# A change to a kernel

A Trainium2 kernel in Tile. Each change is traced through the code before it is run; then its result is given, and at the end why.

## The inputs

From the reference program:

~~~python
D_MODEL = 1024
BATCH = 1
SEQ = 256
DEPTH = 2
CHUNK = 64
WINDOW = 128
WIN_CHUNKS = WINDOW // CHUNK
BAND = (WIN_CHUNKS + 1) * CHUNK
HEAD_DIM = 64
ATTN_WIDTH = D_MODEL // 2
N_Q_HEADS = ATTN_WIDTH // HEAD_DIM
N_KV_HEADS = N_Q_HEADS // 4
KV_WIDTH = N_KV_HEADS * HEAD_DIM
LRU_WIDTH = D_MODEL
LRU_BLOCKS = 16
LRU_BLOCK = LRU_WIDTH // LRU_BLOCKS
CONV_WIDTH = 4
LRU_C = 8.0
N_MEM = 256
MEM_HEADS = 4
MEM_WIDTH = D_MODEL // 2
MEM_HEAD_DIM = MEM_WIDTH // MEM_HEADS
N_BRANCH = 3
D_FF = 11 * D_MODEL // 4
EPS = 1e-6
IN_WIDTH = ATTN_WIDTH + 2 * KV_WIDTH + 2 * LRU_WIDTH + MEM_WIDTH + N_BRANCH * D_MODEL
kernel_name = 'hybrid_swa_rglru_memory_macaron'
~~~

The reference program's inputs, by name, type and shape:

~~~text
x: float32 [1, 256, 1024]
mem: float32 [1, 256, 1024]
ffn1_norm: float32 [2, 1024]
ffn1_w_gate: float32 [2, 1024, 2816]
ffn1_w_up: float32 [2, 1024, 2816]
ffn1_w_down: float32 [2, 2816, 1024]
mix_norm: float32 [2, 1024]
w_in: float32 [2, 1024, 6400]
gate_bias: float32 [2, 3072]
attn_sinks: float32 [2, 8]
w_attn_out: float32 [2, 512, 1024]
conv_w: float32 [2, 4, 1024]
conv_b: float32 [2, 1024]
lru_wa: float32 [2, 16, 64, 64]
lru_ba: float32 [2, 1024]
lru_wx: float32 [2, 16, 64, 64]
lru_bx: float32 [2, 1024]
lru_lambda: float32 [2, 1024]
w_lru_out: float32 [2, 1024, 1024]
mem_norm: float32 [2, 1024]
w_mem_kv: float32 [2, 1024, 1024]
w_mem_out: float32 [2, 512, 1024]
w_out: float32 [2, 1024, 1024]
ffn2_norm: float32 [2, 1024]
ffn2_w_gate: float32 [2, 1024, 2816]
ffn2_w_up: float32 [2, 1024, 2816]
ffn2_w_down: float32 [2, 2816, 1024]
final_norm: float32 [1024]
~~~

## The kernel

This version passes the check below.

~~~python
import numpy as np
import concourse.bass as bass
import concourse.bacc as bacc
import concourse.tile as tile
from concourse import mybir
from concourse.bass_utils import run_bass_kernel_spmd
F32 = mybir.dt.float32
F32R = mybir.dt.float32r
I32 = mybir.dt.int32
AF = mybir.ActivationFunctionType
ALU = mybir.AluOpType
AX = mybir.AxisListType
D = 1024
S = 256
DEPTH = 2
KT = D // 128
D_FF = 2816
FT = D_FF // 128
N_MEM = 256
NQ = 8
HB = 8
EPS = 1e-6
BIG = 1e30
NBLK = 2 * 1728
NSLAB = NBLK // HB
WIN_SCALE = 0.125
MEM_SCALE = 128.0 ** -0.5
AHEAD = 3
LOAD_AHEAD = 5
C_Q, C_K, C_V, C_XR, C_YR, C_CQ, C_G = 0, 512, 640, 768, 1792, 2816, 3328
VEC8 = ("ffn1_norm", "mix_norm", "ffn2_norm", "mem_norm", "conv_b", "lru_ba", "lru_bx", "lru_lambda")
def vec_layout():
    off, n = {}, 0
    for l in range(DEPTH):
        for v in VEC8:
            off[v, l] = n
            n += 8
        off["gate_bias", l] = n
        n += 24
        off["conv_w", l] = n
        n += 32
        off["attn_sinks", l] = n
        n += 8
    off["final_norm", 0] = n
    n += 8
    return off, n
VOFF, NVEC = vec_layout()
def cols(c):
    return slice(c, c + 128)
class Halves:
    def __init__(self, t, nm, n=KT):
        self.slots = [t.big(nm, F32R, (128, 4, 2, 256)) for _ in range((n + 3) // 4)]
    def both(self, k):
        return self.slots[k // 4][:, k % 4, :, :].rearrange("p a n -> p (a n)")
    def hi(self, k, n=1):
        return self.part(k, n, 0)
    def lo(self, k, n=1):
        return self.part(k, n, 1)
    def part(self, k, n, i):
        s = self.slots[k // 4]
        return s[:, k % 4, i, :] if n == 1 else s[:, k % 4:k % 4 + n, i, :]
class Trunk:
    def __init__(self, tc, xT, memT, wpack, pk, const, outT):
        self.tc, self.nc = tc, tc.nc
        self.xT, self.memT, self.wpack, self.pkd, self.constd, self.outT = xT, memT, wpack, pk, const, outT
        self.order = []
        self.prepped = 0
        self.wtiles = {}
        self.dmaed = 0
        self.stages = {}
        self.now = 0
        self.tasks = []
        self.uid = 0
    def name(self, s):
        self.uid += 1
        return f"{s}_{self.uid}"
    def pools(self, ctx):
        tc = self.tc
        e = ctx.enter_context
        self.pc = e(tc.tile_pool(name="const", bufs=1))
        self.pbig = e(tc.tile_pool(name="big", bufs=14))
        self.ph4 = e(tc.tile_pool(name="h4", bufs=3))
        self.ps2 = e(tc.tile_pool(name="s2", bufs=4))
        self.ps1 = e(tc.tile_pool(name="s1", bufs=3))
        self.psm = e(tc.tile_pool(name="sm", bufs=2))
        self.pst = e(tc.tile_pool(name="stage", bufs=5))
        self.phl = e(tc.tile_pool(name="hl", bufs=5))
        self.pmm = e(tc.tile_pool(name="mm", bufs=3, space=bass.MemoryType.PSUM))
        self.patt = e(tc.tile_pool(name="att", bufs=2, space=bass.MemoryType.PSUM))
    def big(self, nm, dt=F32, shape=(128, 8, 256)):
        return self.pbig.tile(list(shape), dt, tag="big", name=self.name(nm))
    def h4(self, nm, dt=F32, shape=(128, 4, 256)):
        return self.ph4.tile(list(shape), dt, tag="h4", name=self.name(nm))
    def s2(self, nm, dt=F32, shape=(128, 2, 256)):
        return self.ps2.tile(list(shape), dt, tag="s2", name=self.name(nm))
    def s1(self, nm, dt=F32, shape=(128, 256)):
        return self.ps1.tile(list(shape), dt, tag="s1", name=self.name(nm))
    def sm(self, nm, shape=(128, 4)):
        return self.psm.tile(list(shape), F32, tag="sm_" + nm, name=self.name(nm))
    def mm(self, nm):
        return self.pmm.tile([128, 2, 2, 256], F32, tag="mm", name=self.name(nm))
    def att(self, nm):
        return self.patt.tile([128, 512], F32, tag="att", name=self.name(nm))
    def vec(self, v, l, i=None, n=8):
        o = VOFF[v, l]
        return self.pk[:, o:o + n] if i is None else self.pk[:, o + i:o + i + 1]
    def at(self, delay, fn, *a):
        self.uid += 1
        self.tasks.append((self.now + delay, self.uid, lambda: fn(*a)))
    def tick(self):
        self.now += 1
        while True:
            due = sorted(t for t in self.tasks if t[0] <= self.now)
            if not due:
                return
            self.tasks.remove(due[0])
            due[0][2]()
    def flush(self):
        self.now -= 1
        self.tick()
    def load(self, n=1):
        s = self.dmaed
        self.dmaed += 1
        st = self.pst.tile([128, HB * 128], F32, tag="stage", name=f"st_{s}")
        self.stages[s] = st
        for i in range(n):
            c = slice(i * HB * 128 // n, (i + 1) * HB * 128 // n)
            self.nc.sync.dma_start(st[:, c], self.wpack[s][:, c])
            yield
    def prep(self, n=1):
        nc = self.nc
        s = self.prepped
        self.prepped += 1
        while self.dmaed < min(s + LOAD_AHEAD, NSLAB):
            list(self.load())
        st = self.stages.pop(s)
        hi = self.phl.tile([128, HB * 128], F32R, tag="hi", name=f"whi_{s}")
        lo = self.phl.tile([128, HB * 128], F32R, tag="lo", name=f"wlo_{s}")
        self.wtiles[s] = (hi, lo)
        for i in range(n):
            c = slice(i * HB * 128 // n, (i + 1) * HB * 128 // n)
            nc.scalar.activation(hi[:, c], st[:, c], AF.Copy)
            nc.vector.tensor_tensor(lo[:, c], st[:, c], hi[:, c].bitcast(F32), op=ALU.subtract)
            yield
    def block(self, w, l, rows, cls, n=1):
        i = len(self.order)
        s, j = divmod(i, HB)
        if j == 0:
            while self.prepped <= min(s + AHEAD, NSLAB - 1):
                list(self.prep())
            self.tick()
        for m in range(n):
            self.order.append((w, l, rows, slice(cls.start + 128 * m, cls.start + 128 * m + 128) if n > 1 else cls))
        hi, lo = self.wtiles[s]
        c = slice(j * 128, (j + n) * 128)
        return hi[:, c], lo[:, c]
    def gemm(self, out, blocks, X, ks=None):
        n = len(blocks)
        both = out.rearrange("p a n -> p (a n)")
        for k in range(n) if ks is None else ks:
            hi, lo = self.block(*blocks[k])
            mm = self.nc.tensor.matmul
            mm(both, hi, X.both(k), start=(k == 0), stop=False)
            mm(out[:, 0, :], lo, X.hi(k), start=False, stop=(k == n - 1))
    def pair(self, nm, mk, X):
        ps = self.mm(nm)
        for m in range(2):
            self.gemm(ps[:, m, :, :], mk(m), X)
        return ps
    def singles(self, nm, mk, X):
        mm = self.nc.tensor.matmul
        for m in range(2):
            out = self.mm(nm)[:, 0, 0, :]
            blocks = mk(m)
            for k, b in enumerate(blocks):
                hi, lo = self.block(*b)
                mm(out, hi, X.hi(k), start=(k == 0), stop=False)
                mm(out, hi, X.lo(k), start=False, stop=False)
                mm(out, lo, X.hi(k), start=False, stop=(k == len(blocks) - 1))
            yield m, out
    def two_pairs(self, nm, mk0, mk1, X, start=False):
        ps = [self.mm(nm) for _ in range(2)]
        tiles = [(p[:, m, :, :], mk(m)) for p, mk in zip(ps, (mk0, mk1)) for m in range(2)]
        if start:
            for k in range(KT):
                for out, blocks in tiles:
                    self.gemm(out, blocks, X, [k])
            return ps
        for ks in (range(KT - 2), range(KT - 2, KT)):
            for out, blocks in tiles[:3]:
                self.gemm(out, blocks, X, ks)
        self.gemm(*tiles[3], X)
        return ps
    def join(self, dst, ps, then=None, late=False):
        self.nc.scalar.copy(dst, ps[:, :, 1, :])
        def add():
            self.nc.vector.tensor_tensor(dst, ps[:, :, 0, :], dst, op=ALU.add)
            if then:
                then()
        add() if late else self.at(1, add)
    def split(self, src, X, k, n, delay=None):
        hi = lambda: self.nc.scalar.activation(X.hi(k, n), src, AF.Copy)
        lo = lambda: self.nc.vector.tensor_tensor(X.lo(k, n), src, X.hi(k, n).bitcast(F32), op=ALU.subtract)
        if delay is None:
            hi()
            lo()
        else:
            self.at(delay, hi)
            self.at(delay + 1, lo)
    def rstd_a(self, parts, root=False):
        ps = self.att("stat")
        for t in range(2):
            for i, a in enumerate(parts):
                self.nc.tensor.matmul(ps[:, t:t + 1], a[:, 128 * t:128 * t + 128], self.ones[:, 0:1],
                                      start=(i == 0), stop=(i == len(parts) - 1))
        r, v, t = (self.sm(s, (128, 2)) for s in ("r", "v", "t"))
        V = self.nc.vector
        V.tensor_scalar(v, ps[:, 0:2], 1.0 / D, EPS, op0=ALU.mult, op1=ALU.add)
        if root:
            self.nc.scalar.activation(t, v, AF.Sqrt)
            V.reciprocal(r, t)
        else:
            V.tensor_scalar(t.bitcast(I32), v.bitcast(I32), 1, None, op0=ALU.logical_shift_right)
            V.tensor_scalar(r.bitcast(I32), t.bitcast(I32), -1, 0x5F3759DF, op0=ALU.mult, op1=ALU.add)
        for _ in range(1 if root else 3):
            V.tensor_tensor(t, r, r, op=ALU.mult)
            V.scalar_tensor_tensor(t, t, -0.5, v, op0=ALU.mult, op1=ALU.mult)
            V.scalar_tensor_tensor(r, t, 1.5, r, op0=ALU.add, op1=ALU.mult)
        return r
    def rstd_b(self, r, R=None):
        ps = self.att("rst")
        for t in range(2):
            self.nc.tensor.matmul(ps[:, 128 * t:128 * t + 128], r[:, t:t + 1].to_broadcast([128, 128]), self.ident,
                                  start=True, stop=True)
        if R is not None:
            self.nc.vector.tensor_copy(R, ps[:, 0:256])
        return ps[:, 0:256]
    class Norm:
        def __init__(self, t, vname, l, split=True):
            self.t, self.acc, self.R, self.v, self.l, self.waiting = t, None, None, vname, l, []
            self.xs, self.sq = None, []
            if split:
                self.xs = Halves(t, "xs")
        def hi_tiles(self, x, k0, n):
            for k in range(k0, k0 + n):
                self.t.nc.scalar.activation(self.xs.hi(k), x[:, k, :], AF.Copy, scale=self.t.vec(self.v, self.l, k))
        def lo_tiles(self, x, k0, n):
            for k in range(k0, k0 + n):
                self.t.nc.vector.scalar_tensor_tensor(
                    self.xs.lo(k), x[:, k, :], self.t.vec(self.v, self.l, k), self.xs.hi(k).bitcast(F32),
                    op0=ALU.mult, op1=ALU.subtract)
        def square(self, x, p):
            sq = self.t.s2("sq")
            self.sq.append(sq)
            self.t.nc.scalar.activation(sq, x[:, 2 * p:2 * p + 2, :], AF.Square)
        def add(self):
            t = self.t
            parts = [self.sq[0][:, m, :] for m in range(2)]
            self.sq.pop(0)
            if self.acc is None:
                self.acc = t.ps1.tile([128, 256], F32, tag="acc", name=t.name("acc"), bufs=1)
            else:
                parts = [self.acc] + parts
            a = parts[0]
            for b in parts[1:]:
                t.nc.vector.tensor_tensor(self.acc, a, b, op=ALU.add)
                a = self.acc
        def on_pair(self, x, p):
            t = self.t
            if self.xs is not None:
                t.at(1, self.hi_tiles, x, 2 * p, 2)
                t.at(1 if p == 2 else 2, self.lo_tiles, x, 2 * p, 2)
            t.at(1, self.square, x, p)
            t.at(3, self.add)
        def on_last(self, x, k):
            self.hi_tiles(x, k, 1)
            self.lo_tiles(x, k, 1)
            if k == KT - 1:
                self.t.at(1, self.square, x, 3)
                self.t.at(2, self.add)
        def then(self, a, b):
            self.t.at(a, self.a)
            self.t.at(b, self.b)
        def a(self):
            self.r = self.t.rstd_a([self.acc])
        def b(self):
            self.R = self.t.ps1.tile([128, 256], F32, tag="R", name=self.t.name("R"), bufs=2)
            self.t.rstd_b(self.r, self.R)
            self.R2 = self.R.unsqueeze(1).to_broadcast([128, 2, 256])
            for f in self.waiting:
                f()
        def when(self, f):
            if self.R is None:
                self.waiting.append(f)
            else:
                f()
    def start(self):
        nc = self.nc
        warm = self.sm("warm")
        nc.gpsimd.memset(warm, 1.0)
        nc.scalar.activation(warm, warm, AF.Silu)
        zero = self.s1("zero")
        nc.vector.memset(zero, 0.0)
        ps = self.att("warm")
        for _ in range(9):
            nc.tensor.matmul(ps[:, 0:128], zero[:, 0:128], zero[:, 128:256], start=True, stop=True)
        self.pk = self.pc.tile([128, NVEC], F32, name="pk")
        g = self.pk[:, 0:8]
        self.x = self.big("x")
        n0 = self.Norm(self, "ffn1_norm", 0)
        self.cst = self.pc.tile([128, 640], F32, name="cst")
        self.ones, self.ident, self.dist = self.cst[:, 0:128], self.cst[:, 128:256], self.cst[:, 256:640]
        ld = lambda p: nc.sync.dma_start(self.x[:, 2 * p:2 * p + 2, :], self.xT[:, 2 * p:2 * p + 2, :])
        ld(0)
        nc.scalar.dma_start(g, self.pkd[:, 0:8])
        for p in range(4):
            list(self.load(2))
            if p < 3:
                ld(p + 1)
        list(self.load())
        nc.sync.dma_start(self.cst, self.constd)
        nc.sync.dma_start(self.pk[:, 8:], self.pkd[:, 8:])
        for p in range(4):
            for k in (2 * p, 2 * p + 1):
                if k % 2:
                    nc.vector.tensor_scalar(n0.xs.hi(k), self.x[:, k, :], g[:, k:k + 1], None, op0=ALU.mult)
                else:
                    nc.scalar.activation(n0.xs.hi(k), self.x[:, k, :], AF.Copy, scale=g[:, k:k + 1])
            n0.lo_tiles(self.x, 2 * p, 2)
            list(self.prep(4 if p == 0 else 2))
        for p in range(4):
            self.at(1, n0.square, self.x, p)
            self.at(1 + p // 2, n0.add)
        n0.then(6, 8)
        return n0
    def lru_consts(self):
        nc, V = self.nc, self.nc.vector
        lc = self.pc.tile([128, 10, 8 * DEPTH], F32, name="lc")
        col = iter(range(10))
        t = lambda nm: lc[:, next(col), :]
        y, ab, z, s, s2, w, acc = (t(f"lc{i}") for i in range(7))
        self.cv, self.cvn, self.cv2 = t("cv"), t("cvn"), t("cv2")
        for l in range(DEPTH):
            V.tensor_scalar(y[:, 8 * l:8 * l + 8], self.vec("lru_lambda", l), -1.0, None, op0=ALU.mult)
        N = 9
        def step1():
            V.scalar_tensor_tensor(ab, y, -1.0, y, op0=ALU.mult, op1=ALU.max)
            nc.scalar.activation(z, ab, AF.Exp, scale=-1.0)
        def step2():
            V.tensor_scalar(s, z, 2.0, None, op0=ALU.add)
            V.reciprocal(w, s)
            V.tensor_tensor(s, z, w, op=ALU.mult)
            V.tensor_tensor(s2, s, s, op=ALU.mult)
            V.tensor_scalar(acc, s2, 1.0 / (2 * N + 1), 1.0 / (2 * N - 1), op0=ALU.mult, op1=ALU.add)
        def series(ks):
            for k in ks:
                V.tensor_tensor(acc, acc, s2, op=ALU.mult)
                V.tensor_scalar(acc, acc, 1.0 / (2 * k + 1), None, op0=ALU.add)
        def step3():
            V.tensor_tensor(acc, acc, s, op=ALU.mult)
            V.tensor_scalar(y, y, 0.0, None, op0=ALU.max)
            V.scalar_tensor_tensor(acc, acc, 2.0, y, op0=ALU.mult, op1=ALU.add)
            V.tensor_scalar(self.cv, acc, -8.0, None, op0=ALU.mult)
            V.tensor_scalar(self.cvn, acc, 8.0, None, op0=ALU.mult)
            V.tensor_scalar(self.cv2, acc, -16.0, None, op0=ALU.mult)
        step1()
        self.at(1, step2)
        self.at(3, series, range(N - 2, N - 5, -1))
        self.at(5, series, range(N - 5, N - 8, -1))
        self.at(7, series, range(N - 8, -1, -1))
        self.at(9, step3)
    def load_mem(self):
        self.mem = self.big("mem")
        self.nc.sync.dma_start(self.mem, self.memT)
    def mem_norm(self):
        n = self.Norm(self, "mem_norm", 0, split=False)
        self.load_mem()
        for p in range(4):
            self.at(5 + p, n.square, self.mem, p)
            self.at(6 + p, n.add)
        def b():
            self.Rm = self.pc.tile([128, 256], F32, name="Rm")
            self.rstd_b(n.r, self.Rm)
        self.at(11, n.a)
        self.at(14, b)
    def mem_split(self, l):
        m = self.mem
        n = self.Norm(self, "mem_norm", l)
        for p in range(4):
            mp = m[:, 2 * p:2 * p + 2, :]
            R2 = self.Rm.unsqueeze(1).to_broadcast([128, 2, 256])
            self.at(2 * p, lambda mp=mp: self.nc.vector.tensor_tensor(mp, mp, R2, op=ALU.mult))
            self.at(2 * p + 3, n.hi_tiles, m, 2 * p, 2)
            self.at(2 * p + 4, n.lo_tiles, m, 2 * p, 2)
        self.mn = n.xs
    def ffn(self, l, w, norm, nxt, last=False):
        nc, V = self.nc, self.nc.vector
        h = Halves(self, "h", FT)
        kb = lambda nm, fp: (lambda m: [(f"{w}_{nm}", l, cols(128 * k), cols(128 * (2 * fp + m))) for k in range(KT)])
        def gate(pg):
            g = self.s2("g")
            def rest():
                V.tensor_tensor(g, g, norm.R2, op=ALU.mult)
                self.at(1, lambda: nc.scalar.activation(g, g, AF.Silu))
            self.join(g, pg, lambda: norm.when(rest))
            return g
        def up(pu, g, fp):
            u = self.s2("u")
            if fp == FT // 2 - 1:
                self.join(u, pu, late=True)
                V.tensor_tensor(u, u, g, op=ALU.mult)
                self.at(1, self.split, u, h, 2 * fp, 2)
                return
            def rest():
                self.at(2, lambda: V.tensor_tensor(u, u, g, op=ALU.mult))
                self.split(u, h, 2 * fp, 2, delay=3)
            self.join(u, pu, lambda: norm.when(rest))
        for fp in range(FT // 2):
            if fp == 0:
                pg, pu = self.two_pairs("pgu", kb("w_gate", fp), kb("w_up", fp), norm.xs, start=not self.order)
                g = gate(pg)
            else:
                g = gate(self.pair("pg", kb("w_gate", fp), norm.xs))
                pu = self.pair("pu", kb("w_up", fp), norm.xs)
            up(pu, g, fp)
        n = self.Norm(self, *nxt)
        down = lambda mp: (lambda m: [(f"{w}_w_down", l, cols(128 * f), cols(128 * (2 * mp + m))) for f in range(FT)])
        if last:
            return self.finish(n, norm, down, h)
        for mp in range(4):
            self.half_step(mp, self.pair("pd", down(mp), h), norm, n)
        return n
    def half_step(self, p, ps, norm, n, then=None):
        V = self.nc.vector
        xp = self.x[:, 2 * p:2 * p + 2, :]
        d = self.s2("d")
        self.nc.scalar.copy(d, ps[:, :, 1, :])
        def add():
            V.tensor_tensor(d, ps[:, :, 0, :], d, op=ALU.add)
            V.scalar_tensor_tensor(d, d, 0.5, norm.R2, op0=ALU.mult, op1=ALU.mult)
            if p == 3:
                for m in range(2):
                    V.tensor_tensor(xp[:, m, :], xp[:, m, :], d[:, m, :], op=ALU.add)
                    n.on_last(self.x, 6 + m)
                return
            V.tensor_tensor(xp, xp, d, op=ALU.add)
            n.on_pair(self.x, p)
            if then:
                then(p)
        if p == 3:
            add()
        else:
            self.at(1, add)
    def half_single(self, k, ps, norm):
        V = self.nc.vector
        d = self.s1("d")
        V.scalar_tensor_tensor(d, ps, 0.5, norm.R, op0=ALU.mult, op1=ALU.mult)
        V.tensor_tensor(self.x[:, k, :], self.x[:, k, :], d, op=ALU.add)
    def finish(self, n, norm, down, h):
        nc, V, A, G = self.nc, self.nc.vector, self.nc.scalar, self.nc.gpsimd
        x = self.x
        g = lambda k: self.vec("final_norm", 0, k)
        xg = self.big("xg")
        def gain(p):
            for k in (2 * p, 2 * p + 1):
                A.activation(xg[:, k, :], x[:, k, :], AF.Copy, scale=g(k))
        for mp in range(3):
            self.half_step(mp, self.pair("pd", down(mp), h), norm, n, lambda p: self.at(1, gain, p))
        warm = self.sm("warm")
        A.activation(warm, self.ident[:, 0:4], AF.Sqrt)
        sq = self.s2("sq")
        for m, ps in self.singles("pd", down(3), h):
            xk = x[:, 6 + m, :]
            self.half_single(6 + m, ps, norm)
            V.tensor_tensor(sq[:, m, :], xk, xk, op=ALU.mult)
            if m == 0:
                V.tensor_tensor(n.acc, n.acc, sq[:, 0, :], op=ALU.add)
            A.activation(xg[:, 6 + m, :], xk, AF.Copy, scale=g(6 + m))
        while self.tasks:
            self.tick()
        R = self.rstd_b(self.rstd_a([n.acc, sq[:, 1, :]], root=True)).unsqueeze(1).to_broadcast([128, 2, 256])
        for p in range(4):
            xp = xg[:, 2 * p:2 * p + 2, :]
            V.tensor_tensor(xp, xp, R, op=ALU.mult)
            (nc.sync, nc.scalar)[p % 2].dma_start(self.outT[:, 2 * p:2 * p + 2, :], xp)
    def mem_kv(self, l):
        nc = self.nc
        assert len(self.order) % 4 == 0
        self.mkv = self.big("mkv")
        kT = self.mkv[:, 0:4, :]
        v = self.mkv[:, 4:8, :].rearrange("p (t a) n -> p t (a n)", t=2)
        for p in range(2):
            ps = self.pair("mk", lambda m: [("w_mem_kv", l, cols(128 * k), cols(128 * (2 * p + m)))
                                            for k in range(KT)], self.mn)
            self.join(kT[:, 2 * p:2 * p + 2, :], ps)
        ps = self.mm("mv").rearrange("p t a n -> p t (a n)")
        for k in range(KT):
            hi, lo = self.block("w_mem_kv", l, cols(128 * k), cols(512), n=4)
            for t in range(2):
                xh, xl = (a[:, 128 * t:128 * t + 128] for a in (self.mn.hi(k), self.mn.lo(k)))
                nc.tensor.matmul(ps[:, t, :], xh, hi, start=(k == 0), stop=False)
                nc.tensor.matmul(ps[:, t, :], xh, lo, start=False, stop=False)
                nc.tensor.matmul(ps[:, t, :], xl, hi, start=False, stop=(k == KT - 1))
        for t in range(2):
            nc.scalar.copy(v[:, t, :], ps[:, t, :])
        self.mk, self.mv = kT, v
    def mix(self, l, norm, nxt):
        nc, V, A, G = self.nc, self.nc.vector, self.nc.scalar, self.nc.gpsimd
        w = lambda base, p: (lambda m: [("w_in", l, cols(128 * k), cols(base + 128 * (2 * p + m))) for k in range(KT)])
        sl = lambda p: slice(2 * p, 2 * p + 2)
        xr, xc = self.big("xr"), self.big("xc")
        xcs = Halves(self, "xcs")
        def project(dst, ps):
            mult = lambda: V.tensor_tensor(dst, dst, norm.R2, op=ALU.mult)
            self.join(dst, ps, lambda: norm.when(mult))
        def conv(p, ps):
            project(xr[:, sl(p), :], ps)
            xq = slice(2 * p, 2 * p + 2)
            tap = lambda c, i: self.vec("conv_w", l, 8 * i + c)
            def first():
                for c in (2 * p, 2 * p + 1):
                    A.activation(xc[:, c, :], xr[:, c, :], AF.Identity, scale=tap(c, 3), bias=self.vec("conv_b", l, c))
            def others(c):
                for d in (1, 2, 3):
                    V.scalar_tensor_tensor(xc[:, c, d:], xr[:, c, :256 - d], tap(c, 3 - d), xc[:, c, d:],
                                           op0=ALU.mult, op1=ALU.add)
            self.at(3, first)
            self.at(4, others, 2 * p)
            self.at(5, others, 2 * p + 1)
            self.split(xc[:, xq, :], xcs, 2 * p, 2, delay=6)
        for p in range(4):
            conv(p, self.pair("pxr", w(C_XR, p), norm.xs))
        gi, r = self.big("gi"), self.big("r")
        def lru_gates(p):
            ps = self.mm("lg")
            for i, nm in enumerate(("lru_wa", "lru_wx")):
                for m in range(2):
                    c = 2 * p + m
                    hi, lo = self.block(nm, l, None, ("bd", c))
                    mm = nc.tensor.matmul
                    mm(ps[:, i, m, :], hi, xcs.hi(c), start=True, stop=False)
                    mm(ps[:, i, m, :], hi, xcs.lo(c), start=False, stop=False)
                    mm(ps[:, i, m, :], lo, xcs.hi(c), start=False, stop=True)
            for m in range(2):
                c = 2 * p + m
                A.activation(r[:, c, :], ps[:, 0, m, :], AF.Sigmoid, bias=self.vec("lru_ba", l, c))
                A.activation(gi[:, c, :], ps[:, 1, m, :], AF.Sigmoid, bias=self.vec("lru_bx", l, c))
            V.tensor_tensor(gi[:, sl(p), :], gi[:, sl(p), :], xc[:, sl(p), :], op=ALU.mult)
        kv = self.ps2.tile([128, 2, 256], F32, tag="kv", name=self.name("kv"), bufs=1)
        ps = self.pair("pkv", w(C_K, 0), norm.xs)
        project(kv, ps)
        vt = self.ps1.tile([128, 2, 128], F32, tag="vt", name=self.name("vt"), bufs=1)
        def v_transpose():
            ps = self.att("pvt")
            for t in range(2):
                nc.tensor.transpose(ps[:, 128 * t:128 * t + 128], kv[:, 1, 128 * t:128 * t + 128], self.ident)
            A.copy(vt.rearrange("p a n -> p (a n)"), ps[:, 0:256])
        self.at(4, v_transpose)
        qcq = self.big("qcq")
        for p in range(4):
            if p < 2:
                ps = self.pair("pq", lambda m: [("w_in", l, cols(128 * k), ("q", 2 * p + m)) for k in range(KT)], norm.xs)
            else:
                ps = self.pair("pcq", w(C_CQ, p - 2), norm.xs)
            project(qcq[:, sl(p), :], ps)
            lru_gates(p)
        a, ms = self.big("a"), self.big("ms")
        def decay(c):
            cv = lambda t: t[:, 8 * l + c:8 * l + c + 1]
            e2, nth = self.s1("e2"), self.s1("nth")
            A.activation(e2, r[:, c, :], AF.Exp, scale=cv(self.cv2))
            A.activation(nth, r[:, c, :], AF.Tanh, scale=cv(self.cvn))
            A.activation(a[:, c, :], r[:, c, :], AF.Exp, scale=cv(self.cv))
            V.scalar_tensor_tensor(ms[:, c, :], e2, 1.0, nth, op0=ALU.add, op1=ALU.mult)
            if c % 4 == 3:
                V.tensor_scalar(ms[:, c - 3:c + 1, :], ms[:, c - 3:c + 1, :], 0.0, None, op0=ALU.max)
        out = {}
        self.attention_tasks(l, kv, vt, qcq, out)
        for c in range(KT):
            self.at(1 + c, decay, c)
        T_LRU = 21
        yr = self.big("yr")
        hv = lambda q: slice(4 * q, 4 * q + 4)
        def root(q):
            h = hv(q)
            A.activation(ms[:, h, :], ms[:, h, :], AF.Sqrt)
        def drive(q):
            h = hv(q)
            V.memset(ms[:, h, 0:1], 1.0)
            V.tensor_tensor(ms[:, h, :], ms[:, h, :], gi[:, h, :], op=ALU.mult)
        def scan(c):
            V.tensor_tensor_scan(gi[:, c, :], a[:, c, :], ms[:, c, :], 0.0, op0=ALU.mult, op1=ALU.add)
        def gelu(q):
            A.activation(yr[:, hv(q), :], yr[:, hv(q), :], AF.Gelu_apprx_tanh)
        def gated(q):
            h = hv(q)
            if q == 0:
                out["R"] = Halves(self, "R")
            V.tensor_tensor(yr[:, h, :], yr[:, h, :], gi[:, h, :], op=ALU.mult)
            self.split(yr[:, h, :], out["R"], 4 * q, 4, delay=1)
        t0 = T_LRU
        for q in range(2):
            self.at(t0 + q, root, q)
            self.at(t0 + 2 + q, gelu, q)
            self.at(t0 + 2 + 4 * q, drive, q)
            for i in range(4):
                self.at(t0 + 3 + 4 * q + i // 2, scan, 4 * q + i)
            self.at(t0 + 5 + 4 * q, gated, q)
        for p in range(4):
            ps = self.pair("pyr", w(C_YR, p), norm.xs)
            project(yr[:, sl(p), :], ps)
        gates = []
        def sig(g, p):
            for c in (2 * p, 2 * p + 1):
                A.activation(gates[g][:, c, :], gates[g][:, c, :], AF.Sigmoid, bias=self.vec("gate_bias", l, 8 * g + c))
        for i in range(12):
            if i < 8:
                self.at(t0 + 4 + i, sig, i // 4, i % 4)
        for g in range(3):
            gt = self.big(f"g{g}")
            gates.append(gt)
            for p in range(4):
                ps = self.pair("pgt", w(C_G + 1024 * g, p), norm.xs)
                project(gt[:, sl(p), :], ps)
                if g == 2:
                    self.at(3, sig, g, p)
        xm = Halves(self, "m")
        while any(k not in out for k in "ACR"):
            self.tick()
        for p in range(4):
            acc = None
            for nm, gt, X, n in (("w_attn_out", gates[0], out["A"], 4), ("w_mem_out", gates[2], out["C"], 4),
                                 ("w_lru_out", gates[1], out["R"], KT)):
                rows = (lambda k: ("q", k)) if nm == "w_attn_out" else (lambda k: cols(128 * k))
                mk = lambda m: [(nm, l, rows(k), cols(128 * (2 * p + m))) for k in range(n)]
                t = self.s2("gated")
                if p == 3 and gt is gates[1]:
                    ps = self.pair("pbr", mk, X)
                    A.copy(t, ps[:, :, 1, :])
                    for m in range(2):
                        tm = t[:, m, :]
                        V.tensor_tensor(tm, ps[:, m, 0, :], tm, op=ALU.add)
                        V.tensor_tensor(tm, tm, gt[:, 6 + m, :], op=ALU.mult)
                        V.tensor_tensor(tm, tm, acc[:, m, :], op=ALU.add)
                        self.split(tm, xm, 6 + m, 1)
                    continue
                def gated(t=t, gt=gt, acc=acc, p=p):
                    V.tensor_tensor(t, t, gt[:, sl(p), :], op=ALU.mult)
                    if acc is not None:
                        V.tensor_tensor(t, t, acc, op=ALU.add)
                self.join(t, self.pair("pbr", mk, X), gated)
                acc = t
            if p < 3:
                self.split(acc, xm, 2 * p, 2, delay=2)
        n = self.Norm(self, *nxt)
        wo = lambda p: (lambda m: [("w_out", l, cols(128 * k), cols(128 * (2 * p + m))) for k in range(KT)])
        def add(p, ps):
            xp = self.x[:, sl(p), :]
            if p == 3:
                for m in range(2):
                    for i in range(2):
                        V.tensor_tensor(xp[:, m, :], ps[:, m, i, :], xp[:, m, :], op=ALU.add)
                    n.on_last(self.x, 6 + m)
                return
            for i in range(2):
                V.tensor_tensor(xp, ps[:, :, i, :], xp, op=ALU.add)
            n.on_pair(self.x, p)
        for p, ps in enumerate(self.two_pairs("pwo", wo(0), wo(1), xm)):
            add(p, ps)
        for p in (2, 3):
            add(p, self.pair("pwo", wo(p), xm))
        return n
    def attention_tasks(self, l, kv, vt, qcq, out):
        nc, V, A, T, G = self.nc, self.nc.vector, self.nc.scalar, self.nc.tensor, self.nc.gpsimd
        k = kv[:, 0, :]
        sinks = self.vec("attn_sinks", l)
        st = {}
        def win_scores(qt, g, js):
            n = 128 * (qt + 1)
            qs = slice(128 * qt, 128 * qt + 128)
            gp = slice(64 * g, 64 * g + 64)
            P = self.h4("P") if js[0] == 0 else st["w", qt, g]
            st["w", qt, g] = P
            d = self.dist[:, 0:128] if qt == 0 else self.dist[:, 128:384]
            ps = self.att("ws").rearrange("p (a n) -> p a n", n=n)
            for j in js:
                T.matmul(ps[:, j - js[0], :], qcq[gp, j, qs], k[gp, 0:n], start=True, stop=True)
            for j in js:
                V.scalar_tensor_tensor(P[:, j, 0:n], d, -8.0 * 2.0 ** -(4 * g + j + 1), ps[:, j - js[0], :],
                                       op0=ALU.mult, op1=ALU.add)
        def win_max(qt, g):
            n = 128 * (qt + 1)
            P = st["w", qt, g]
            mx, ng, es, den = (self.sm(s) for s in ("mx", "ng", "es", "den"))
            sk = sinks[:, 4 * g:4 * g + 4]
            V.tensor_reduce(mx, P[:, :, 0:n], axis=AX.X, op=ALU.max)
            V.scalar_tensor_tensor(mx, mx, WIN_SCALE, sk, op0=ALU.mult, op1=ALU.max)
            V.tensor_scalar(ng, mx, -1.0, None, op0=ALU.mult)
            V.tensor_tensor(es, sk, mx, op=ALU.subtract)
            st["w", qt, g] = (P, ng, es, den)
        def win_exp(qt, g):
            n = 128 * (qt + 1)
            P, ng, es, den = st["w", qt, g]
            for j in range(4):
                A.activation(P[:, j, 0:n], P[:, j, 0:n], AF.Exp, scale=WIN_SCALE, bias=ng[:, j:j + 1],
                             accum_out=den[:, j:j + 1])
            A.activation(es, es, AF.Exp)
        def normalise(P, den):
            V.reciprocal(den, den)
            V.tensor_tensor(P, P, den.unsqueeze(2).to_broadcast([128, 4, P.shape[2]]), op=ALU.mult)
        def win_norm(qt, g):
            P, ng, es, den = st["w", qt, g]
            V.tensor_tensor(den, den, es, op=ALU.add)
            normalise(P[:, :, 0:128 * (qt + 1)], den)
            st["w", qt, g] = P
        def win_transpose(qt, g):
            P = st.pop(("w", qt, g))
            if "P0" not in st:
                st["P0"] = self.big("PT0", F32, (128, 2, 4, 256))
                st["P1"] = self.h4("PT1", F32, (128, 2, 4, 128))
            for t in range(qt + 1):
                ps = self.att("wt").rearrange("p (a n) -> p a n", n=128)
                for j in range(4):
                    T.transpose(ps[:, j, :], P[:, j, 128 * t:128 * t + 128], self.ident)
                A.copy(st["P0"][:, g, :, 128 * qt:128 * qt + 128] if t == 0 else st["P1"][:, g, :, :], ps)
        def win_values():
            out["A"] = Halves(self, "A", 4)
            ps = self.mm("wv").rearrange("p a b n -> p (a b) n")
            for j in range(4):
                for t in range(2):
                    for g in range(2):
                        gp = slice(64 * g, 64 * g + 64)
                        if t == 0:
                            T.matmul(ps[gp, j, :], vt[:, 0, gp], st["P0"][:, g, j, :], start=True, stop=False)
                        else:
                            T.matmul(ps[gp, j, 128:256], vt[:, 1, gp], st["P1"][:, g, j, :], start=False, stop=True)
            self.split(ps, out["A"], 0, 4, delay=0)
        def mem_scores(qt):
            qs = slice(128 * qt, 128 * qt + 128)
            ng, den = self.sm("ng"), self.sm("den")
            tiles = []
            for i in range(2):
                ps = self.att("ms").rearrange("p (a n) -> p a n", n=256)
                tiles.append(ps)
                for h in range(2):
                    T.matmul(ps[:, h, :], qcq[:, 4 + 2 * i + h, qs], self.mk[:, 2 * i + h, :], start=True, stop=True)
                V.tensor_reduce(ng[:, 2 * i:2 * i + 2], ps, axis=AX.X, op=ALU.max)
            V.tensor_scalar(ng, ng, -MEM_SCALE, None, op0=ALU.mult)
            st["m", qt] = (tiles, ng, den)
        def mem_exp(qt):
            tiles, ng, den = st["m", qt]
            P = self.h4("P")
            for h in range(4):
                A.activation(P[:, h, :], tiles[h // 2][:, h % 2, :], AF.Exp, scale=MEM_SCALE, bias=ng[:, h:h + 1],
                             accum_out=den[:, h:h + 1])
            st["m", qt] = (P, den)
        def mem_norm(qt):
            P, den = st["m", qt]
            normalise(P, den)
            st["m", qt] = P
        def mem_transpose(qt):
            P = st.pop(("m", qt))
            if "M" not in st:
                st["M"] = self.big("MT", F32, (128, 4, 2, 256))
            for t in range(2):
                ps = self.att("mt").rearrange("p (a n) -> p a n", n=128)
                for h in range(4):
                    T.transpose(ps[:, h, :], P[:, h, 128 * t:128 * t + 128], self.ident)
                A.copy(st["M"][:, :, t, 128 * qt:128 * qt + 128], ps)
        def mem_values():
            out["C"] = Halves(self, "C", 4)
            ps = self.mm("mv").rearrange("p a b n -> p (a b) n")
            for h in range(4):
                for t in range(2):
                    T.matmul(ps[:, h, :], self.mv[:, t, 128 * h:128 * h + 128], st["M"][:, h, t, :],
                             start=(t == 0), stop=(t == 1))
            self.split(ps, out["C"], 0, 4, delay=0)
        for (qt, g), ts in (((0, 0), (1, 3, 4, 7)), ((0, 1), (3, 5, 6, 9)), ((1, 0), (10, 12, 13, 15)),
                            ((1, 1), (13, 15, 16, 18))):
            for i in range(qt + 1):
                self.at(ts[0] + i, win_scores, qt, g, range(2 * i, 2 * i + 2) if qt else range(4))
            self.at(ts[0] + qt, win_max, qt, g)
            for t, f in zip(ts[1:], (win_exp, win_norm, win_transpose)):
                self.at(t, f, qt, g)
        for qt, ts in enumerate(((16, 17, 19, 22), (19, 20, 22, 24))):
            for t, f in zip(ts, (mem_scores, mem_exp, mem_norm, mem_transpose)):
                self.at(t, f, qt)
        self.at(20, win_values)
        self.at(26, mem_values)
    def run(self):
        nc = self.nc
        n = self.start()
        for l in range(DEPTH):
            if l == 0:
                self.at(10, self.mem_norm)
                self.at(26, self.mem_split, 0)
                self.at(32, self.lru_consts)
            else:
                self.at(10, self.load_mem)
                self.at(14, self.mem_split, 1)
            n = self.ffn(l, "ffn1", n, ("mix_norm", l))
            n.then(5, 7)
            self.mem_kv(l)
            n = self.mix(l, n, ("ffn2_norm", l))
            n.then(5, 7)
            last = l + 1 == DEPTH
            n = self.ffn(l, "ffn2", n, ("final_norm", 0, False) if last else ("ffn1_norm", l + 1), last)
            if not last:
                n.then(5, 7)
        assert len(self.order) == NBLK
QROWS = [np.r_[64 * j:64 * j + 64, 256 + 64 * j:256 + 64 * j + 64] for j in range(4)]
def pack_weights(order, inp):
    out = np.zeros((NSLAB, 128, HB, 128), np.float32)
    for i, (w, l, rows, cls) in enumerate(order):
        dst = out[i // HB, :, i % HB, :]
        if rows is None:
            c = cls[1]
            dst[0:64, 0:64] = inp[w][l, 2 * c]
            dst[64:128, 64:128] = inp[w][l, 2 * c + 1]
            continue
        if isinstance(rows, tuple):
            rows = QROWS[rows[1]]
        if isinstance(cls, tuple):
            cls = QROWS[cls[1]]
        dst[...] = inp[w][l][rows, cls]
    return out.reshape(NSLAB, 128, HB * 128)
def pack_vectors(inp):
    pk = np.zeros((128, NVEC), np.float32)
    for (v, l), o in VOFF.items():
        if v == "final_norm":
            a = inp[v].reshape(8, 128).T
        elif v == "attn_sinks":
            a = np.broadcast_to(inp[v][l], (128, 8))
        else:
            a = inp[v][l].reshape(-1, 128).T
        pk[:, o:o + a.shape[1]] = a
    return pk
def constants():
    i = np.arange(256)
    dist = np.abs(i[:, None] - i[None, :]).astype(np.float32)
    qc, kc = i[:, None] // 64, i[None, :] // 64
    dist[(kc > qc) | (kc < qc - 2)] = BIG
    return np.concatenate([np.ones((128, 128)), np.eye(128), dist[:128, :128], dist[128:, :]], axis=1).astype(np.float32)
def feature_major(a):
    return np.ascontiguousarray(a.reshape(S, KT, 128).transpose(2, 1, 0))
def kernel(**inputs):
    from contextlib import ExitStack
    inp = {k: np.asarray(v) for k, v in inputs.items()}
    nc = bacc.Bacc("TRN2", target_bir_lowering=False, num_devices=1)
    d_in = lambda nm, shape: nc.dram_tensor(nm, shape, F32, kind="ExternalInput").ap()
    xT, memT = d_in("xT", (128, KT, S)), d_in("memT", (128, KT, N_MEM))
    wpack = d_in("wpack", (NSLAB, 128, HB * 128))
    pk, cst = d_in("pk", (128, NVEC)), d_in("cst", (128, 640))
    outT = nc.dram_tensor("outT", (128, KT, S), F32, kind="ExternalOutput").ap()
    with tile.TileContext(nc) as tc:
        with ExitStack() as ctx:
            t = Trunk(tc, xT, memT, wpack, pk, cst, outT)
            t.pools(ctx)
            ctx.enter_context(tc.manual_schedule())
            t.run()
    arrays = {
        "xT": feature_major(inp["x"][0]),
        "memT": feature_major(inp["mem"][0]),
        "wpack": pack_weights(t.order, inp),
        "pk": pack_vectors(inp),
        "cst": constants(),
    }
    r = run_bass_kernel_spmd(nc, [arrays], core_ids=[0])
    o = np.asarray(r.results[0]["outT"])
    return np.ascontiguousarray(o.transpose(2, 1, 0).reshape(1, S, D))
~~~

## The check

Each version is built for the chip and then run in the instruction-level simulator with its race detector on. The run must end, and the outputs must be finite and agree with the reference within bounds. A version can fail by a data race, a semaphore race, a deadlock, NaN or inf, wrong values, a read of memory that it has not written, or a refusal by the build. The simulator fills memory that was never written with NaN and refuses most reads of bytes that still belong to an earlier tile. Tile gives a tile its slot at its first write; tiles of one tag take their slots in the order in which the code first writes them, while other ready work may be reordered; a deadlock over slots is found when the kernel is built.

## Change 1, to the kernel above

~~~diff
--- before.py
+++ after.py
@@ -213,7 +213,8 @@
             for i, a in enumerate(parts):
                 self.nc.tensor.matmul(ps[:, t:t + 1], a[:, 128 * t:128 * t + 128], self.ones[:, 0:1],
                                       start=(i == 0), stop=(i == len(parts) - 1))
-        r, v, t = (self.sm(s, (128, 2)) for s in ("r", "v", "t"))
+        r = self.psm.tile([128, 2], F32, tag="sm_rstd", name=self.name("rstd"), bufs=3)
+        v, t = self.sm("v", (128, 2)), self.sm("t", (128, 2))
         V = self.nc.vector
         V.tensor_scalar(v, ps[:, 0:2], 1.0 / D, EPS, op0=ALU.mult, op1=ALU.add)
         if root:
@@ -524,10 +525,11 @@
                 for d in (1, 2, 3):
                     V.scalar_tensor_tensor(xc[:, c, d:], xr[:, c, :256 - d], tap(c, 3 - d), xc[:, c, d:],
                                            op0=ALU.mult, op1=ALU.add)
-            self.at(3, first)
-            self.at(4, others, 2 * p)
-            self.at(5, others, 2 * p + 1)
-            self.split(xc[:, xq, :], xcs, 2 * p, 2, delay=6)
+            late = (0, 0, 1, 2)[p]
+            self.at(3 + late, first)
+            self.at(4 + late, others, 2 * p)
+            self.at(5 + late, others, 2 * p + 1)
+            self.split(xc[:, xq, :], xcs, 2 * p, 2, delay=6 + late)
         for p in range(4):
             conv(p, self.pair("pxr", w(C_XR, p), norm.xs))
         gi, r = self.big("gi"), self.big("r")
@@ -545,7 +547,8 @@
                 c = 2 * p + m
                 A.activation(r[:, c, :], ps[:, 0, m, :], AF.Sigmoid, bias=self.vec("lru_ba", l, c))
                 A.activation(gi[:, c, :], ps[:, 1, m, :], AF.Sigmoid, bias=self.vec("lru_bx", l, c))
-            V.tensor_tensor(gi[:, sl(p), :], gi[:, sl(p), :], xc[:, sl(p), :], op=ALU.mult)
+            gx = gi[:, sl(p), :]
+            self.at(2, lambda: V.tensor_tensor(gx, gx, xc[:, sl(p), :], op=ALU.mult))
         kv = self.ps2.tile([128, 2, 256], F32, tag="kv", name=self.name("kv"), bufs=1)
         ps = self.pair("pkv", w(C_K, 0), norm.xs)
         project(kv, ps)
@@ -562,7 +565,7 @@
                 ps = self.pair("pq", lambda m: [("w_in", l, cols(128 * k), ("q", 2 * p + m)) for k in range(KT)], norm.xs)
             else:
                 ps = self.pair("pcq", w(C_CQ, p - 2), norm.xs)
-            project(qcq[:, sl(p), :], ps)
+            self.join(qcq[:, sl(p), :], ps)
             lru_gates(p)
         a, ms = self.big("a"), self.big("ms")
         def decay(c):
@@ -575,7 +578,7 @@
             if c % 4 == 3:
                 V.tensor_scalar(ms[:, c - 3:c + 1, :], ms[:, c - 3:c + 1, :], 0.0, None, op0=ALU.max)
         out = {}
-        self.attention_tasks(l, kv, vt, qcq, out)
+        self.attention_tasks(l, kv, vt, qcq, norm.r, out)
         for c in range(KT):
             self.at(1 + c, decay, c)
         T_LRU = 21
@@ -670,11 +673,19 @@
         for p in (2, 3):
             add(p, self.pair("pwo", wo(p), xm))
         return n
-    def attention_tasks(self, l, kv, vt, qcq, out):
+    def attention_tasks(self, l, kv, vt, qcq, rq, out):
         nc, V, A, T, G = self.nc, self.nc.vector, self.nc.scalar, self.nc.tensor, self.nc.gpsimd
         k = kv[:, 0, :]
         sinks = self.vec("attn_sinks", l)
         st = {}
+        rw, rm, inv, slopes = (self.sm(s, (128, n)) for s, n in (("rw", 2), ("rm", 2), ("inv", 2), ("slopes", 16)))
+        def factors():
+            V.tensor_scalar(rw, rq, WIN_SCALE, None, op0=ALU.mult)
+            V.tensor_scalar(rm, rq, MEM_SCALE, None, op0=ALU.mult)
+            V.reciprocal(inv, rw)
+            for h in range(NQ):
+                V.tensor_scalar(slopes[:, 2 * h:2 * h + 2], inv, -(2.0 ** -(h + 1)), None, op0=ALU.mult)
+        factors()
         def win_scores(qt, g, js):
             n = 128 * (qt + 1)
             qs = slice(128 * qt, 128 * qt + 128)
@@ -686,7 +697,8 @@
             for j in js:
                 T.matmul(ps[:, j - js[0], :], qcq[gp, j, qs], k[gp, 0:n], start=True, stop=True)
             for j in js:
-                V.scalar_tensor_tensor(P[:, j, 0:n], d, -8.0 * 2.0 ** -(4 * g + j + 1), ps[:, j - js[0], :],
+                s = 2 * (4 * g + j) + qt
+                V.scalar_tensor_tensor(P[:, j, 0:n], d, slopes[:, s:s + 1], ps[:, j - js[0], :],
                                        op0=ALU.mult, op1=ALU.add)
         def win_max(qt, g):
             n = 128 * (qt + 1)
@@ -694,7 +706,7 @@
             mx, ng, es, den = (self.sm(s) for s in ("mx", "ng", "es", "den"))
             sk = sinks[:, 4 * g:4 * g + 4]
             V.tensor_reduce(mx, P[:, :, 0:n], axis=AX.X, op=ALU.max)
-            V.scalar_tensor_tensor(mx, mx, WIN_SCALE, sk, op0=ALU.mult, op1=ALU.max)
+            V.scalar_tensor_tensor(mx, mx, rw[:, qt:qt + 1], sk, op0=ALU.mult, op1=ALU.max)
             V.tensor_scalar(ng, mx, -1.0, None, op0=ALU.mult)
             V.tensor_tensor(es, sk, mx, op=ALU.subtract)
             st["w", qt, g] = (P, ng, es, den)
@@ -702,7 +714,7 @@
             n = 128 * (qt + 1)
             P, ng, es, den = st["w", qt, g]
             for j in range(4):
-                A.activation(P[:, j, 0:n], P[:, j, 0:n], AF.Exp, scale=WIN_SCALE, bias=ng[:, j:j + 1],
+                A.activation(P[:, j, 0:n], P[:, j, 0:n], AF.Exp, scale=rw[:, qt:qt + 1], bias=ng[:, j:j + 1],
                              accum_out=den[:, j:j + 1])
             A.activation(es, es, AF.Exp)
         def normalise(P, den):
@@ -745,13 +757,13 @@
                 for h in range(2):
                     T.matmul(ps[:, h, :], qcq[:, 4 + 2 * i + h, qs], self.mk[:, 2 * i + h, :], start=True, stop=True)
                 V.tensor_reduce(ng[:, 2 * i:2 * i + 2], ps, axis=AX.X, op=ALU.max)
-            V.tensor_scalar(ng, ng, -MEM_SCALE, None, op0=ALU.mult)
+            V.tensor_scalar(ng, ng, rm[:, qt:qt + 1], -1.0, op0=ALU.mult, op1=ALU.mult)
             st["m", qt] = (tiles, ng, den)
         def mem_exp(qt):
             tiles, ng, den = st["m", qt]
             P = self.h4("P")
             for h in range(4):
-                A.activation(P[:, h, :], tiles[h // 2][:, h % 2, :], AF.Exp, scale=MEM_SCALE, bias=ng[:, h:h + 1],
+                A.activation(P[:, h, :], tiles[h // 2][:, h % 2, :], AF.Exp, scale=rm[:, qt:qt + 1], bias=ng[:, h:h + 1],
                              accum_out=den[:, h:h + 1])
             st["m", qt] = (P, den)
         def mem_norm(qt):
~~~

### Trace

1. Hunks in diff order.
 - `rstd_a`: `r` moves from tag `sm_r` (2 slots) to `sm_rstd` with `bufs=3`; `v` and `t` keep their tags.
 - `conv`: delays 3, 4, 5, 6 grow by `late = (0, 0, 1, 2)[p]`; touches `xr`, `xc`, `xcs`.
 - `lru_gates`: the multiply `gi *= xc` is deferred by two ticks.
 - `qcq`: `project` becomes `self.join`, so q and cq stay without the norm factor.
 - `attention_tasks` receives `norm.r` as `rq`.
 - New tiles `rw`, `rm`, `inv` (128,2) and `slopes` (128,16) in `psm`, filled by `factors()`.
 - `win_scores`, `win_max`, `win_exp`, `mem_scores`, `mem_exp` take per-partition scalars from them.

2. Is the `sm_rstd` tile still held when `factors()` reads it? `norm` in `mix` is the Norm returned by `ffn1`, with `n.then(5, 7)`. `mem_kv` consumes 32 + 32 blocks, which is 8 slabs and 8 ticks, so `a` and `b` run before `mix` starts and `norm.r` exists. The `mem_norm` statistics of layer 0 fall around tick 21, inside `ffn1` (66 slabs). The next `rstd_a` is that of `ffn2_norm`, traced after `factors()`. At most a couple of these tiles overlap, against three slots, so no slot is requested ahead of a pending reader.

3. Does `conv` still finish before `lru_gates` reads `xcs`? Blocks before `mix`: 352 + 176 + 64 = 592, a multiple of 8. A layer is 1728 blocks = 216 slabs, so layer 1 has the same alignment. Call T the tick after the last `pxr` pair; the four pairs end at T-6, T-4, T-2, T.
 - p=0: split hi at T, lo at T+1.
 - p=1: hi T+2, lo T+3.
 - p=2: delay 7, hi T+5, lo T+6.
 - p=3: delay 8, hi T+8, lo T+9.

 Consumers: `pkv` takes T+1 and T+2, `pq` 0 takes T+3 and T+4, and `lru_gates(0)` opens a slab at T+5. `pq` 1 starts at j=4 and ticks to T+6 and T+7; `lru_gates(1)` fills that slab at T+7. `pcq` 2 takes T+8 and T+9, `lru_gates(2)` T+10; `pcq` 3 takes T+11 and T+12, `lru_gates(3)` T+12. Each gate call uses `c = 2 * p + m`, exactly the split p: T+5 against T+1, T+7 against T+3, T+10 against T+6, T+12 against T+9. All are written first.

4. Inside the conv chain for p=3: add and R2 multiply at T+1, `first` at T+5, `others` at T+6 and T+7, split hi at T+8. For p=2 `others` are at T+3 and T+4, split hi at T+5. The order within each chain is kept, so `xc` is complete before it is split.

5. Deferred multiply: `self.at(2, lambda: V.tensor_tensor(gx, gx, xc[:, sl(p), :], op=ALU.mult))`. Could `p` be rebound by the outer loop? It is the parameter of `lru_gates`, one per call, and `gx` is local. The last one runs at T+14. The first use of `gi` as an input is `drive` at `t0 + 2`, with `t0 = 21`, i.e. T+35. Nothing rewrites `xc` or `gi` in between.

6. `xc` now lives to T+14, while `a` and `ms` are first written at T+13 by `decay(0)`. Can this stall the `big` tag with 14 slots? Before T+13 the greatest set is x 1, xs 2, mkv 1, xr 1, xc 1, xcs 2, qcq 1, r 1, gi 1 = 11. At T+13 `xr` (last read T+7) and `xcs` (last read T+12) have all accessors traced earlier. Still pending are x, xs twice, mkv, xc, qcq, r, gi = 8, and with `a`, `ms` 10. No new first write depends on a reader traced behind it; the later PT0 comes after `xc` is finished.

7. Is `qcq` complete before the scores? The last add is at T+13; `win_scores` for (0, 0) is also due at T+13, but sorting is by `(time, uid)` and the add was registered first. The q pairs were added by T+8, and `mem_scores` starts at T+28. `norm.R2` was the only factor dropped.

8. Are the algebra and orientation right? `rstd_a` uses `a[:, 128 * t:...]` as the stationary operand, so column t holds token 128t + partition. Per the Trainium skill's "TensorE" page a matmul is `lhsT.T @ rhs`; with `qcq[gp, j, qs]` stationary, queries lie on partitions. So `rw[:, qt:qt + 1]` is the right query factor. `k` is still projected with R2.
 - Window: P = q·k + d·slopes, with slopes column `2 * h + qt` equal to -(2^-(h+1)) / rw. Times rw this gives rw·q·k - 2^-(h+1)·d. The earlier form, -8·2^-(h+1)·0.125, gives the same slope. The read index `2 * (4 * g + j) + qt` spans 0 to 15, matching `2 * h:2 * h + 2`.
 - Max: rw is positive, so max(P)·rw is the max of the scaled values, then compared with the sink.
 - Memory: `ng` = max·rm·(-1), and exp uses scale rm; consistent.

9. Does BIG overflow? 1e30 times at most 0.5/rw, with rw = 0.125/rms: about 4e30·rms, below 3e38 for any rms under 1e7. The exponent argument is a large finite negative, as it was. `inv` is finite since r is positive.

10. Operand legality. `scalar_tensor_tensor` reads `d` in SBUF, one PSUM tensor and an SBUF [P,1] scalar; the skill's PSUM page allows one PSUM tensor input and does not count pointer scalars. `tensor_scalar` with `rm[:, qt:qt + 1]` and immediate -1.0 mixes a pointer and an immediate; the skill's scalar-operand page says an immediate is fp32 whatever the other scalar's dtype, and both are fp32 here. ACTIVATE with `scale` and `bias` both pointers is described on the skill's ScalarE page. All start at partition 0. `factors()` runs at trace time T+12, before every reader, and writes all 16 columns.

11. Space, per partition in bytes, small tiles rounded to 32. big 114688, h4 12288, s2 8192, kv 2048, s1 3072, acc 1024, R 2048, vt 1024, stage 20480, hi and lo 40960: 205824. Const: pk 1056, cst 2560, lc 640, Rm 1024, giving 211104. sm: rstd 96, seven old tags 448, rw, rm and inv 192, slopes 128 = 864. Total 211968 against about 212800: about 800 bytes remain.

12. Same-engine chains in `factors` (rw to inv to slopes) are read-after-write on VectorE; Tile tracks these through the tile accesses and emits the needed waits. `rw` and `rm` of layer 1 use the second of two slots, so nothing blocks.

13. Weighing: the riskiest new access is the read of `xcs` by `lru_gates(3)` behind the longer conv delay; it closes with lo traced at T+9 and the read at T+12. The long-lived `norm.r` closes with `bufs=3` and its early read in `factors()`. The remaining doubt is the narrow SBUF margin, which fits by the sum in step 11. No fault was found, so the version is expected to run and agree.

Verdict before the run: it passes the check (chance of passing: 90 in 100).

### Result

The version passed the check. It also gave the right result on a Trainium2 chip.

## Why change 1 passed

A near version produced NaN or inf:

~~~text
NonfiniteError: dt.float32@P_350_2747_set:[[1024, 128], [1, 128]]_acted has 1984 nonfinite elements, 12.109375%
~~~

From that version to this one:

~~~diff
--- before.py
+++ after.py
@@ -679,11 +679,11 @@
         sinks = self.vec("attn_sinks", l)
         st = {}
-        rw, rm, slopes = self.sm("rw", (128, 2)), self.sm("rm", (128, 2)), self.sm("slopes", (128, 16))
+        rw, rm, inv, slopes = (self.sm(s, (128, n)) for s, n in (("rw", 2), ("rm", 2), ("inv", 2), ("slopes", 16)))
         def factors():
             V.tensor_scalar(rw, rq, WIN_SCALE, None, op0=ALU.mult)
             V.tensor_scalar(rm, rq, MEM_SCALE, None, op0=ALU.mult)
-            V.reciprocal(slopes[:, 14:16], rw)
-            for h in range(NQ - 1, -1, -1):
-                V.tensor_scalar(slopes[:, 2 * h:2 * h + 2], slopes[:, 14:16], -(2.0 ** -(h + 1)), None, op0=ALU.mult)
+            V.reciprocal(inv, rw)
+            for h in range(NQ):
+                V.tensor_scalar(slopes[:, 2 * h:2 * h + 2], inv, -(2.0 ** -(h + 1)), None, op0=ALU.mult)
         factors()
         def win_scores(qt, g, js):
~~~

The easiest place to break is `factors()`: every slope must be the unmodified reciprocal of `rw` times a negative power of two. `V.reciprocal(inv, rw)` followed by `V.tensor_scalar(slopes[:, 2 * h:2 * h + 2], inv, ...)` keeps source and destination apart.

The near version kept the reciprocal in `slopes[:, 14:16]` and began at h = 7, whose destination is those same columns. That first trip replaced it with minus 2^-8 of itself, so heads 6 to 0 got positive slopes. With BIG = 1e30, masked keys became the row maximum. In `win_exp`, scale times P plus `ng` then leaves a rounding residue enormous beside any finite exponent; a positive residue gives inf.

The message fits: `P`, step 1024, 128 by 128, is one head of the qt = 0 tile. 1984 is 31 times 64: likely 31 of the 64 queries that have 64 masked keys each, those in which the residue came out positive. That row split is inferred from the count. The rule, a source overwritten before its last read, comes from the code; program order is correctly kept, so no race is involved.

The other risks close too: the conv splits precede each gate, and rw scales maximum and exponent alike.

The trace in hindsight. The forecast was right. Steps 8 and 9 decided it: negative slopes of -(2^-(h+1)) / rw, and masked exponents that stay "a large finite negative". Step 12 names the chain "rw to inv to slopes", but no step asks whether `inv` survives all eight trips of the loop, which is what the near version got wrong; step 13 ranked `xcs` riskiest instead. On recount gate 3 reads at T+12 after lo at T+9, and the sum is 211968 of about 212800 bytes, about 800 spare. The build's acceptance settles the SBUF margin doubt, and the run and the chip result settle the values for this version. The near version on a chip: not run.

To carry over. When a loop derives several values from one stored factor, check that no trip writes the columns holding that factor before the last trip reads it. In a masked softmax, also check the sign that multiplies the large mask constant.
